# A change to a kernel

A Trainium2 kernel in raw Bass. Each change is traced through the code before it is run; then its result is given, and at the end why.

## The inputs

From the reference program:

~~~python
D_MODEL = 1024
BATCH = 1
SEQ = 1024
DEPTH = 2
DEC_BATCH = 8
DEC_SEQ = 1
PAST_LEN = 512
PAGE_SIZE = 128
N_A_LAYERS = DEPTH // 2
N_B_LAYERS = DEPTH - N_A_LAYERS
CHUNK = 128
CM_EXPAND = 2
CM_WIDTH = CM_EXPAND * D_MODEL
CM_GROUPS = 8
CM_GROUP_DIM = CM_WIDTH // CM_GROUPS
FA_HEAD_DIM = 64
FA_HEADS = D_MODEL // FA_HEAD_DIM
FA_WIDTH = FA_HEADS * FA_HEAD_DIM
Q_BLOCK = 128
DEEPNORM_ALPHA = (2.0 * DEPTH) ** 0.25
DEEPNORM_BETA = (8.0 * DEPTH) ** -0.25
FORGET_BIAS_INIT = 2.0
LN_EPS = 1e-5
kernel_name = 'hybrid_gmlp_fox_yoco_step'
~~~

The reference program's inputs, by name, type and shape:

~~~text
x_prompt: float32 [1, 1024, 1024]
x_sample: float32 [8, 1, 1024]
c_prompt: float32 [1, 1024]
c_sample: float32 [8, 1024]
cache_k: float32 [40, 128, 16, 64]
cache_v: float32 [40, 128, 16, 64]
cache_logf: float32 [40, 128, 16]
page_table: int32 [8, 4]
w_ada: float32 [2, 1024, 3072]
b_ada: float32 [2, 3072]
ln_g: float32 [2, 1024]
ln_b: float32 [2, 1024]
cm_w_in: float32 [1, 1024, 6144]
cm_b_in: float32 [1, 6144]
cm_ln_v_g: float32 [1, 2048]
cm_ln_v_b: float32 [1, 2048]
cm_w_s: float32 [1, 8, 128, 128]
cm_b_s: float32 [1, 8, 128]
cm_w_out: float32 [1, 2048, 1024]
cm_b_out: float32 [1, 1024]
kv_w: float32 [1024, 2064]
kv_b: float32 [2064]
fa_w_in: float32 [1, 1024, 2048]
fa_b_in: float32 [1, 2048]
fa_w_out: float32 [1, 1024, 1024]
fa_b_out: float32 [1, 1024]
~~~

## The kernel

This version passes the check below. Parts that the changes do not touch are left out, as marked.

~~~python
from contextlib import ExitStack
import concourse.bass as bass
from concourse import mybir
F32 = mybir.dt.float32
F32R = mybir.dt.float32r
BF16 = mybir.dt.bfloat16
I32 = mybir.dt.int32
ACT = mybir.ActivationFunctionType
ALU = mybir.AluOpType
AX = mybir.AxisListType
P = 128
D = 1024
KB = D // P
T = 1024
# ... lines 15 to 42 left out
def wait(eng, sem, value):
    if isinstance(value, int) and value <= 0:
        return
    eng.wait_ge(sem, value)
def settle(eng, sem):
    eng.sem_inc(sem, 1)
def trunk(nc, units, w_ada0, w_ada, c_t, x_t, cols_d, ws_t, bs_row, ln_rows, table, cache_k, cache_v, cache_f,
          y_out, ys_out, k_out, v_out, f_out, kqv_s_out, vn_out):
    ctx = ExitStack()
    with ctx:
        sems = {}
        def S(name):
            if name not in sems:
                sems[name] = ctx.enter_context(nc.semaphore(name))
            return sems[name]
# ... lines 58 to 102 left out
        rT = at("rT", [P, KB, T], F32, R3)
# ... lines 104 to 217 left out
        def bank(b):
            return ps[b // 2][:, b % 2, :]
# ... lines 220 to 248 left out
        FA_LOAD = [AGAIN.get(b, b) if half >= 1 and b >= JOINT else b for b, half in FA_ORDER]
        FA_BLOCK = list(range(KB)) + sorted(AGAIN, reverse=True)
        FA_SLOT = [(U_FA + b) % 2 for b in FA_BLOCK]
        FA_PREV = [max([p for p in range(i) if FA_SLOT[p] == FA_SLOT[i]], default=0) for i in range(len(FA_BLOCK))]
        FA_RAW = [(U_FA + i) // 2 + 1 for i in range(KB)]
        for i in range(KB, len(FA_BLOCK)):
            FA_RAW.append(FA_RAW[FA_PREV[i]] + 1)
        FA_FREED = {max(m for m in range(STEPS) if FA_LOAD[m] == FA_PREV[i]): i for i in range(2, len(FA_BLOCK))}
        FIRST_HALF = KB + JOINT
        TILE_AT = {11: 0, 12: 1, 13: 2}
        ACT_TILES = (4, 7)
        TILE_PAIR = (1, 1, 1, 1, 2, 1, 0, 2)
        TILE_AFTER = (0, 1, 2, 3, 0, 4, 0, 5)
        SCORED = 4 * KB
        KIND = (0, 1, 2, 3)
        SCALED = (1, 3)
        ROWS_AT = (3, 2, 2, 2)
        FOLD_AT = (6, 5, 5, 4)
        def v_block(part, kt, h):
            return Vst[:, part, kt, h:h + 2, :].rearrange("p a d -> p (a d)")
        def chunk(c):
            half, kt = (0, c) if c < 4 else (1, c - 4)
            return half, kt, (kt - 4 * half) * P if kt >= 4 * half else 0, (c + half) % 2, kt >= 4 * half
        def peak_out(qt, h):
            return ps[1 + qt % 2][:, h, 0:(qt + 1) * P] if qt < 4 else pair(2 - h)[:, 0:(qt + 1) * P]
        def columns(t):
            return slice(t * P, (t + 1) * P)
        def fa_bank(m):
            return bank(m if m in (2, 3) else m % 2)[:, 0:fa_width(m)]
        def ln_pair(t, n0):
            if n0 == 0:
                return 2 if t == TT - 2 else 1
            return TILE_PAIR[t]
        def x1_columns(t):
            return columns(2 if t == TT - 1 else t % 2)
        def out_parts(bb):
            if bb < KB:
                return [(bank(2 * (bb % 2) + t)[:, 0:TE // 2], t * TE // 2, (t + 1) * TE // 2) for t in range(2)]
            return [(bank(bb % 2)[:, 0:TA - TE], TE, TA)]
# ... lines 288 to 294 stand in the diff
            for t in range(3):
                last = eng_op(t, third(s, t), sb[:, t * TH:(t + 1) * TH], *rest)
            return last
        scr_x = nc.dram_tensor("scr_x", [KB, P, T], F32, kind="Internal").ap()
        scr_c = nc.dram_tensor("scr_c", [H, T], F32, kind="Internal").ap()
        scr_q = nc.dram_tensor("scr_q", [KB, NS, P], F32, kind="Internal").ap()
        scr_k = nc.dram_tensor("scr_k", [NS * NP, P, D], F32, kind="Internal").ap()
        scr_f = nc.dram_tensor("scr_f", [P, NP, NS, H], F32, kind="Internal").ap()
        scr_s = nc.dram_tensor("scr_s", [LATE, P, NS * NP * 2], F32, kind="Internal").ap()
        block = ctx.enter_context(nc.Block())
        @block.sync
        def _(sp):
            def fetch(u, slot):
                if isinstance(u, int) and u in (U_OUT + 1, U_OUT + 2):
                    u = 2 * U_OUT + 3 - u
                sp.dma_start(raw[:, slot, :, :], units[u - WB if isinstance(u, int) and u >= U_AGAIN else u, :, :, :]).then_inc(S(f"raw_in{slot}"), 16)
            sp.dma_start(cT[:, :, :], c_t).then_inc(S("c_in"), 16)
            sp.dma_start(cols[:, :], cols_d).then_inc(S("c_in"), 16)
            def first_ada(q):
                cs = slice(q % 2 * 2 * P, (q % 2 + 1) * 2 * P)
                for g in (q // 2, q // 2 + 2):
                    sp.dma_start(ada_first[:, g, :, cs], w_ada0[:, g, :, cs]).then_inc(S(f"ada_in{q}"), 16)
            def first_x(q):
                sp.dma_start(xT[:, 2 * q:2 * q + 2, :], x_t[:, 2 * q:2 * q + 2, :]).then_inc(S(f"x_in{q}"), 16)
            for q in range(4):
                first_ada(q)
                if q < 2:
                    fetch(q, q)
                first_x(q)
            sp.dma_start(wsT[:, :, :], ws_t).then_inc(S("ws_in"), 16)
            sp.dma_start(bs_b[:, :, :], bs_row.broadcast_to([P, KB, P])).then_inc(S("ws_in"), 16)
            sp.dma_start(ptab[:, :], table).then_inc(S("ws_in"), 16)
            def load(u, slot, i=None):
                wait(sp, S("lo_ready"), u - 1)
                fetch(u, slot)
            with sp.Fori(0, WB // 2 - 1) as i:
                for s in range(2):
                    load(2 * i + 2 + s, s)
            for j in range(1):
# ... lines 334 to 489 left out
        def _(pool):
            g = nc.gpsimd
            g.memset(ident[:, :], 1.0).then_inc(S("pc"), 1)
            g.memset(ones[:, :].bitcast(F32), 1.0).then_inc(S("pc"), 1)
            g.memset(maskb[:, :], MASKED).then_inc(S("pc"), 1)
            g.memset(identb[:, :], 1.0).then_inc(S("pc"), 1)
            g.memset(maskp[:, :], 1.0).then_inc(S("pc"), 1)
            pool.wait_ge(S("pc"), 5)
            for m in (ident, identb):
                g.affine_select(out=m[:, :], in_=m[:, :], compare_op=ALU.is_equal, fill=0.0, base=0,
                                pattern=[[-1, P]], channel_multiplier=1).then_inc(S("pc"), 1)
            g.affine_select(out=maskb[:, :], in_=maskb[:, :], compare_op=ALU.is_gt, fill=0.0, base=0,
                            pattern=[[-1, P]], channel_multiplier=1).then_inc(S("pc"), 1)
            g.affine_select(out=maskp[:, :], in_=maskp[:, :], compare_op=ALU.is_ge, fill=0.0, base=0,
                            pattern=[[-H, NS]], channel_multiplier=1).then_inc(S("pc"), 1)
            pool.wait_ge(S("pc"), 9)
            g.affine_select(out=maskp[:, :], in_=maskp[:, :], compare_op=ALU.is_ge, fill=0.0, base=H - 1,
                            pattern=[[H, NS]], channel_multiplier=-1).then_inc(S("pc"), 1)
            pool.wait_ge(S("ws_in"), 48)
            g.affine_select(out=wsT[:, :, :], in_=wsT[:, :, :], compare_op=ALU.is_ge, fill=0.0, base=0,
                            pattern=[[0, KB], [1, P]], channel_multiplier=-1).then_inc(S("ws_ready"), 1)
            def norm_v(j):
                wait(pool, S("spatial_done"), j)
                pool.wait_ge(S("v_norm"), 1)
                g.tensor_tensor(vcur[:, :, :], V[:, j, :, :], wide(vr[:, :], P), ALU.mult).then_inc(S("vcur_step"), 1)
                pool.wait_ge(S("vcur_step"), 2 * j + 1)
                g.tensor_tensor(vcur[:, :, :], vcur[:, :, :], wide(vnm[:, :], P), ALU.add)\
                    .then_inc(S("vcur_step"), 1)
            pool.wait_ge(S("lo_ready"), 4)
            for b in range(NS):
                for p in range(NP):
                    page = pool.value_load(ptab[0:1, b * NP + p:b * NP + p + 1], min_val=0, max_val=cache_k.shape[0] - 1)
                    pool.dma_start(scr_k[b * NP + p, :, :], cache_k[bass.ds(page, 1), :, :].rearrange("a t f -> (a t) f"))\
                        .then_inc(S("pages_in0"), 16)
                    pool.dma_start(scr_f[:, p, b, :], cache_f[bass.ds(page, 1), :, :].rearrange("a t h -> (a t) h"))\
                        .then_inc(S("pages_in0"), 16)
            pool.wait_ge(S("v_norm"), 1)
            norm_v(0)
            with pool.Fori(1, WB) as j:
                norm_v(j)
            pool.wait_ge(S("vn_s"), 1)
            pool.dma_start(vn_out, vnS[:, :, :]).then_inc(S("vn_out"), 16)
            def store_x(t):
                pool.wait_ge(S("x1f_ready"), t + 1)
                pool.wait_ge(S("x1f_upper"), t + 1)
                pool.dma_start(scr_x[:, :, t * P:(t + 1) * P].rearrange("k p t -> p k t"), x1f[:, :, x1_columns(t)])\
                    .then_inc(S(f"scr_x_out{t % 2}"), 16)
            def x_low(t):
                pool.wait_ge(S("x1_hi"), t + 1)
                g.tensor_tensor(x_lo[:, :, t * P:(t + 1) * P], x1f[:, :, x1_columns(t)],
                                x_hi[:, :, t * P:(t + 1) * P].bitcast(F32), ALU.subtract).then_inc(S("x1_ready"), 1)
            for t in range(TT - 2):
                store_x(t)
                x_low(t)
            x_low(TT - 2)
            store_x(TT - 2)
            store_x(TT - 1)
            def scale(j, q, k0, k1):
                slot = (U_B + q) % 2
                if k0 == 0:
                    pool.wait_ge(S(f"raw_in{slot}"), 16 * (2 * j + (U_B + q) // 2 + 1))
                    if isinstance(j, int) and 4 * j + q == 1:
                        pool.wait_ge(S("hl_used"), U_B)
                    else:
                        pool.wait_ge(S("mm"), 12 * j + 3 * q - 3)
                settle(pool, S("settled"))
                ins = g.tensor_tensor(w_sc[:, slot, k0:k1, :], raw[:, slot, k0:k1, :], wide(one_p[:, k0:k1], P), ALU.mult)
                if k1 == KB:
                    ins.then_inc(S("w_scaled"), 1)
            pool.wait_ge(S("gate_ready"), 1)
            scale(0, 1, 0, KB)
            pool.wait_ge(S("f_step"), 3)
            pool.dma_start(f_out, fp[:, :]).then_inc(S("f_out"), 16)
            pool.wait_ge(S("f_step"), 4)
            pool.dma_start(scr_c, fc[:, :]).then_inc(S("scr_c"), 16)
            pool.wait_ge(S("scr_c"), 16)
            def load_c(j, h):
                pool.dma_start(ckb[:, h, :], scr_c[bass.ds(2 * j + h, 1), :].broadcast_to([P, T])
                               if not isinstance(j, int) else scr_c[2 * j + h:2 * j + h + 1, :].broadcast_to([P, T]))\
                    .then_inc(S(f"ckb_in{h}"), 16)
            def store_k(j):
                pool.wait_ge(S("ev_h"), 6 * j + 2)
                settle(pool, S("settled"))
                pool.dma_start(k_out[j, :, :], kf[:, :]).then_inc(S("k_out"), 16)
            def store_v(j):
                pool.wait_ge(S("ev_h"), 6 * j + 6)
                settle(pool, S("settled"))
# ... lines 577 to 653 left out
        def _(act):
# ... lines 655 to 719 left out
            act_zu(0)
            with act.Fori(1, WB - 1) as j:
                act_zu(j)
            act_zu(WB - 1)
            for k in range(WB):
                if k >= 2:
                    y_high(k)
                if k in SPLIT_AT:
                    u = SPLIT_AT[k]
                    hi(u, u % 2, u // 2 + 1)
            def tile_sums(t):
                n, mean_t, ssq_t = 7 + 3 * ACT_TILES.index(t), lmv[:, t % 2, 0:1], lmv[:, t % 2, 1:2]
                src, spare = halves(pair(ln_pair(t, TT))), y2_rest[:, 6:8, 0:HALF]
                act.wait_ge(S("ln_tr"), TT + t + 1)
                act.wait_ge(S("yo_ready"), t - 1)
                A(spare, src, ACT.Identity, accum_out=mean_t).then_inc(S("act_step"), 1)
                act.wait_ge(S("act_step"), n + 1)
                A(mean_t, mean_t, ACT.Copy, scale=-1.0 / D).then_inc(S("act_step"), 1)
                act.wait_ge(S("act_step"), n + 2)
                A(spare, src, ACT.Square, bias=mean_t, accum_out=ssq_t).then_inc(S("act_step"), 1)
                act.wait_ge(S("act_step"), n + 3)
                A(lr[:, t % 2:t % 2 + 1], ssq_t, ACT.Sqrt, bias=eps_col[:, 0:1], scale=1.0 / D).then_inc(S("ln_sqrt"), 1)
            def sample_rows_act(h):
                act.wait_ge(S("fs_used"), h + 1)
                A(fs_row[:, h * 512:(h + 1) * 512], bank(6 + h), ACT.Copy).then_inc(S("fs_row"), 1)
            def layer_norm_root(t, n0):
                if n0 == 0 or t not in ACT_TILES:
                    act.wait_ge(S("ln_var"), n0 + t + 1 - (sum(a < t for a in ACT_TILES) if n0 else 0))
                    A(lr[:, t % 2:t % 2 + 1], lr[:, t % 2:t % 2 + 1], ACT.Sqrt).then_inc(S("ln_sqrt"), 1)
            def layer_norm_hat(t, n0, dst, free):
                act.wait_ge(S("ln_stat"), n0 + t + 1)
                wait(act, S(free), t - 1)
                src = pair(ln_pair(t, n0))
                A(dst, src.rearrange("p (a b) -> p a b", b=P), ACT.Identity, bias=lnm[:, t % 2:t % 2 + 1], scale=lr[:, t % 2:t % 2 + 1])\
                    .then_inc(S("ln_hat"), 1)
            def x1_back_act(t):
                act.wait_ge(S("ln1_back"), t + 1)
                if 2 <= t < TT - 1:
# ... lines 758 to 764 stand in the diff
            def x1_hi(t):
                act.wait_ge(S("x1f_ready"), t + 1)
                act.wait_ge(S("x1f_upper"), t + 1)
                if t in (0, TE // P):
                    act.wait_ge(S("hl_used"), U_AGAIN if t == 0 else U_F)
                A(x_hi[:, :, t * P:(t + 1) * P], x1f[:, :, x1_columns(t)], ACT.Copy).then_inc(S("x1_hi"), 1)
            def split_hi(j, q):
                u = U_B + 4 * j + q
                slot = (U_B + q) % 2
                if q in SCALED:
                    act.wait_ge(S("w_scaled"), 2 * j + (q + 1) // 2)
                    settle(act, S("settled"))
                    A(w_hi[:, slot, :, :], w_sc[:, slot, :, :], ACT.Copy).then_inc(S("hi_ready"), 1)
                    return
                n = 2 * j + (U_B + q) // 2 + 1
                free = ("hl_used", u - 1) if isinstance(j, int) and 4 * j + q < 2 else ("mm", 12 * j + 3 * q - 3)
                hi(u, slot, n, *free)
            def hat1_act(t):
                layer_norm_hat(t, 0, xhat[:, :, columns(t % 2)], "ln1_back")
            def norm1_act(t):
                layer_norm_root(t, 0)
                hat1_act(t)
            def back1_act(t):
                x1_back_act(t)
                x1_hi(t)
            for bb in range(2 * KB):
                for s in range(2):
                    n = 2 * (bb - KB) + s
                    u = U_OUT + 2 * bb + s + 1
                    if u >= U_BOTH:
                        hi(u, u % 2, u // 2 + 1)
                    if n - 2 in FORWARD_AT:
                        hat1_act(FORWARD_AT[n - 2])
                    if n - 1 in BACK_AT:
                        back1_act(BACK_AT[n - 1])
                    if n - 1 in FORWARD_AT:
                        layer_norm_root(FORWARD_AT[n - 1], 0)
                if bb == 0:
                    act.wait_ge(S("gate_ready"), 1)
                act.wait_ge(S("hl_used"), U_OUT + (2 * bb + 2 if bb else 3))
                wait(act, S("r_ready"), bb)
# ... lines 806 to 812 stand in the diff
            norm1_act(7)
            x1_hi(5)
            back1_act(6)
            back1_act(7)
            def z_tanh(j, half):
                act.wait_ge(S("mm"), 12 * j + half + 11)
                if half == 0:
                    act.wait_ge(S("hbz_ready"), j + 1)
                    act.wait_ge(S("kq_lo"), 4 * j + 2)
                    act.wait_ge(S("k_out"), 16 * j + 16)
                settle(act, S("settled"))
                A(zth[:, half, :], bank(half), ACT.Tanh, bias=hbz2[:, 0:1], scale=0.5).then_inc(S("z_th2"), 1)
            def evac(j, q, half):
                kind = KIND[q]
                src = bank(half)
                cs = slice(half * HALF, half * HALF + HALF)
                act.wait_ge(S("mm"), 1 if isinstance(j, int) and 12 * j + 3 * q + half == 0 else 12 * j + 3 * q + half + 2)
                if q == 0:
                    if isinstance(j, int) and j == 0:
                        act.wait_ge(S("x1_ready"), TT)
                        for t in range(2):
                            act.wait_ge(S(f"scr_x_out{t}"), 16 * TT // 2)
                    wait(act, S("k_out"), 16 * j)
                    wait(act, S("kq_lo"), 4 * j)
                    wait(act, S("zs_done"), 4 * j)
                    dst, bias = kf, col_at("b_kqvz", j)
                elif q == 2:
                    if isinstance(j, int) and j == 0:
                        act.wait_ge(S("scr_c"), 16)
                        act.wait_ge(S("cc_mm"), 1)
                    wait(act, S("v_out"), 16 * j)
                    wait(act, S("vt_done"), j)
                    dst, bias = vT, col_at("b_kqvz", 2 * KB + j)
                else:
                    wait(act, S("kq_lo"), 4 * j)
                    act.wait_ge(S("ev_s"), 4 * j + 2)
                    dst, bias = qf, kqvzS[:, 1, j, 8:9]
                settle(act, S("settled"))
                A(dst[:, cs], src, ACT.Identity, bias=bias).then_inc(S("ev_h"), 1)
            def take_sums(j, half):
                act.wait_ge(S("pv_done"), 24 * j + 8 + 16 * half)
                if isinstance(j, int) and j == 0 and half == 0:
                    act.wait_ge(S("vn_out"), 16)
                wait(act, S("o_step"), 8 * j + 4 * half)
                settle(act, S("settled"))
                A(rc[0:HD, :], bank(6)[HD:P, :], ACT.Copy).then_inc(S("o_sums"), 1)
# ... lines 859 to 1019 left out
        def _(dve):
# ... lines 1021 to 1184 left out
            with dve.Fori(1, WB - 1) as j:
                dve_zu(j)
            dve_zu(WB - 1)
            for k in range(Y_FIRST, WB):
                y_low(k)
            def gates(layer, bname):
                a = 24 * layer + 16
                link(v.tensor_scalar(g1[:, :], mT[:, a:a + 8, 8], 1.0, None, ALU.add))
                v.tensor_scalar(gS[:, :, :], mT[:, a:a + 8, 0:NS], 1.0, None, ALU.add)
                link(v.tensor_tensor(gb[:, :], g1[:, :], col(bname), ALU.mult))
            dve.wait_ge(S("ada0_mm"), 5)
            link(modulation(bank(6)[:, 0:18], 14 + 2 * WB))
            gates(0, "b_out")
            v.tensor_scalar(one_p[:, :], mT[:, 32:40, 8], 1.0, None, ALU.add).then_inc(S("gate_ready"), 1)
            def residual_s(x):
                link(v.tensor_tensor(rS[:, :, :], rS[:, :, :], gS[:, :, :], ALU.mult))
                link(v.scalar_tensor_tensor(rS[:, :, :], x, ALPHA, rS[:, :, :], ALU.mult, ALU.add))
            def tile_stats(t, n0):
                dve.wait_ge(S("ln_tr"), n0 + t + 1)
                for h in range(2):
                    last = v.bn_stats(lst[:, h, :], ps[ln_pair(t, n0)][:, h, :])
                link(last)
                if n0 == 0:
                    wait(dve, S("ln_hat"), t - 1)
                link(v.bn_aggr(lmv[:, t % 2, :], lst[:, :, :].rearrange("p a b -> p (a b)")))
                v.tensor_scalar(lr[:, t % 2:t % 2 + 1], lmv[:, t % 2, 1:2], EPS, None, ALU.add)\
                    .then_inc(S("ln_var"), 1)
            def tile_root(t, n0):
                dve.wait_ge(S("ln_sqrt"), n0 + t + 1)
                link(v.reciprocal(lr[:, t % 2:t % 2 + 1], lr[:, t % 2:t % 2 + 1]))
            def layer_norm_stats(t):
                tile_stats(t, 0)
                tile_root(t, 0)
                v.scalar_tensor_tensor(lnm[:, t % 2:t % 2 + 1], lmv[:, t % 2, 0:1], -1.0, lr[:, t % 2:t % 2 + 1],
                                       ALU.mult, ALU.mult).then_inc(S("ln_stat"), 1)
            def x1_back(t):
                dve.wait_ge(S("ln1_back"), t + 1)
                if 2 <= t < TT - 1:
# ... lines 1223 to 1229 stand in the diff
            def split_lo(j, q):
                (lo_scaled if q in SCALED else lo)(U_B + 4 * j + q, (U_B + q) % 2)
            def decode_in():
                residual_s(xS[:, :, :])
                link(sample_norm(2, rS[:, :, :], KB, "ln_g", 0, "ln_b", x1S[:, :, 0:NS]))
                v.tensor_copy(x1S[:, :, 8], mT[:, 24:32, 8])
                v.tensor_copy(hS[:, :, 8], mT[:, 24:32, 8])
                link(v.tensor_scalar(hS[:, :, 0:NS], mT[:, 32:40, 0:NS], 1.0, None, ALU.add))
                link(v.tensor_tensor(hS[:, :, 0:NS], hS[:, :, 0:NS], x1S[:, :, 0:NS], ALU.mult))
                v.tensor_tensor(hS[:, :, 0:NS], hS[:, :, 0:NS], mT[:, 24:32, 0:NS], ALU.add).then_inc(S("s_in"), 1)
            for bb in range(2 * KB):
                for s in range(2):
                    n = 2 * (bb - KB) + s
                    u = U_OUT + 2 * bb + s + 1
                    if u >= U_BOTH:
                        lo(u, u % 2)
                    if n - 1 in BACK_AT:
                        x1_back(BACK_AT[n - 1])
                    if n - 1 in FORWARD_AT:
                        layer_norm_stats(FORWARD_AT[n - 1])
                b = bb % KB
                dve.wait_ge(S("fg_ready"), bb + 1)
                dve.wait_ge(S(f"xb_in{bb % 2}"), 16 * (bb // 2 + 1))
                c0, c1 = (0, TE) if bb < KB else (TE, T)
                if bb >= KB:
                    v.tensor_scalar(rS[:, b, :], bank(bb % 2)[:, T - TE:TA - TE], col("b_out", b), None, ALU.add)
# ... lines 1256 to 1261 stand in the diff
            layer_norm_stats(7)
            x1_back(5)
            def take_samples(j, q):
                first = isinstance(j, int) and 4 * j + q == 0
                dve.wait_ge(S("mm"), 2 if first else 12 * j + 3 * q + 1)
                settle(dve, S("settled"))
                v.tensor_copy(samp[:, :], bank(4)[:, 0:P] if first else bank(1)[:, 0:P]).then_inc(S("samp_ready"), 1)
            def evac_s(j, q):
                kind = KIND[q]
                dve.wait_ge(S("samp_fold"), 4 * j + q + 1)
                src = bank(5)[:, 0:9] if isinstance(j, int) and 4 * j + q == 0 else bank(1)[:, P:P + 9]
                v.tensor_scalar(kqvzS[:, kind, j, :], src, col_at("b_kqvz", kind * KB + j), None, ALU.add)\
                    .then_inc(S("ev_s"), 1)
                if q == 3:
                    dve.wait_ge(S("ev_s"), 4 * j + 4)
                    wait(dve, S("z_th2"), 2 * j)
                    v.tensor_scalar(hbz2[:, :], kqvzS[:, 3, j, 8:9], 0.5, None, ALU.mult).then_inc(S("hbz_ready"), 1)
            def z_evac(j, half):
                cs = slice(half * HALF, half * HALF + HALF)
                dve.wait_ge(S("z_th2"), 2 * j + half + 1)
                settle(dve, S("settled"))
                if isinstance(j, int) and j == 0:
                    for t in range(2):
                        dve.wait_ge(S(f"scr_x_out{t}"), 16 * TT // 2)
                v.tensor_scalar(y2T[:, j, cs], bank(half), kqvzS[:, 3, j, 8:9], 0.5, ALU.add, ALU.mult).then_inc(S("zs_done"), 1)
            def z_gate(j, half):
                cs = slice(half * HALF, half * HALF + HALF)
                dve.wait_ge(S("zs_done"), 4 * j + 2 * half + 1)
                v.scalar_tensor_tensor(y2T[:, j, cs], zth[:, half, :], 1.0, y2T[:, j, cs], ALU.add, ALU.mult)\
                    .then_inc(S("zs_done"), 1)
            def v_lo(j):
                dve.wait_ge(S("v_hi"), j + 1)
                settle(dve, S("settled"))
                v.tensor_tensor(Vst[:, 1, :, 0:3:2, :], pair(3).rearrange("p (t h d) -> p t h d", t=TT, h=2),
                                Vst[:, 0, :, 0:3:2, :].bitcast(F32), ALU.subtract)\
                    .then_inc(S("v_hl"), 1)
            def kq_low(j, n):
                tile, src = ((KA, kf), (QA, qf))[n]
# ... lines 1300 to 1378 left out
                else:
                    dve.wait_ge(S("arg_ready"), 24 * j + 2 * c)
                v.tensor_tensor(mb[:, :, off:off + P], mb[:, :, off:off + P], over(maskb[:, :], 2), ALU.add)\
                    .then_inc(S("mb_masked"), 1)
            def exponents(j, c):
                half, kt, off, slot, diag = chunk(c)
                if c == 0:
                    mask_block(j, 0)
                if diag:
                    dve.wait_ge(S("mb_masked"), 8 * j + kt + 1)
                for h in range(2):
                    r = (2 * c + h) % 4
                    dve.wait_ge(S("s_done"), 24 * j + 2 * c + h + 1)
                    wait(dve, S("pv_done"), 24 * j + 2 * c + h - 3)
                    if c in (0, 4) and h == 0:
                        dve.wait_ge(S("mb_ready"), 2 * j + half + 1)
                    if c == 0 and h == 0:
                        dve.wait_ge(S("cph_in"), j + 1)
                    settle(dve, S("settled"))
                    v.scalar_tensor_tensor(parg[:, r, off:HALF], ps[1 + slot][:, h, off:HALF], cph[:, h, kt:kt + 1],
                                           mb[:, h, off:HALF], ALU.add, ALU.add).then_inc(S("arg_ready"), 1)
                if c in (0, 1, 2, 7, 8, 9, 10):
                    mask_block(j, c + 1)
            def gate_o(j, half):
                cs = slice(half * HALF, half * HALF + HALF)
                dve.wait_ge(S("pv_done"), 24 * j + 8 + 16 * half)
                dve.wait_ge(S("zs_done"), 4 * j + (2 if isinstance(j, int) and j == KB - 1 and half == 0 else 4))
                settle(dve, S("settled"))
                v.tensor_tensor(y2T[0:HD, j, cs], bank(6)[0:HD, :], y2T[0:HD, j, cs], ALU.mult)
                v.tensor_tensor(y2T[HD:P, j, cs], bank(7)[HD:P, :], y2T[HD:P, j, cs], ALU.mult).then_inc(S("o_step"), 1)
            def invert(j, half, part):
                if part == 0:
                    dve.wait_ge(S("o_sums"), 4 * j + 2 * half + 2)
                    settle(dve, S("settled"))
                ps_ = slice(part * HALF // 2, (part + 1) * HALF // 2)
                v.reciprocal(rc[:, ps_], rc[:, ps_]).then_inc(S("o_step"), 1)
            def divide_o(j, half):
                cs = slice(half * HALF, half * HALF + HALF)
                dve.wait_ge(S("o_step"), 8 * j + 4 * half + 3)
# ... lines 1418 to 1425 stand in the diff
            dve.wait_ge(S("f_mm"), 1)
            v.tensor_scalar(fp[:, 0:HALF], bank(1)[0:H, :], f_bias, None, ALU.add).then_inc(S("f_evac"), 1)
            decode_in()
            dve.wait_ge(S("hl_used"), U_B)
            v.tensor_scalar(fp[:, HALF:T], bank(2)[0:H, :], f_bias, None, ALU.add)
            dve.wait_ge(S("f_mm"), 2)
            v.tensor_scalar(fp[:, T:TA], bank(3)[0:H, H:H + NS], f_bias, None, ALU.add).then_inc(S("f_evac"), 1)
            dve.wait_ge(S("f_evac"), 2)
            v.tensor_scalar(fe[:, :], fp[:, :], -1.0, None, ALU.mult).then_inc(S("f_step"), 1)
            dve.wait_ge(S("f_step"), 1)
            v.tensor_tensor(fe[:, :], fe[:, :], fp[:, :], ALU.max).then_inc(S("f_step"), 1)
            split_lo(0, 1)
            take_samples(0, 0)
            v.memset(f_ones[:, :], 1.0)
            evac_s(0, 0)
            take_samples(0, 1)
            evac_s(0, 1)
            dve.wait_ge(S("act_step"), 7)
            v.scalar_tensor_tensor(fp[:, :], fp[:, :], 0.0, fe[:, :], ALU.min, ALU.subtract).then_inc(S("f_step"), 1)
            dve.wait_ge(S("f_step"), 3)
            v.tensor_copy(fS[:, :], fp[:, T:TA])
            link(v.tensor_tensor_scan(fc[:, :], f_ones[:, :], fp[:, 0:T], 0.0, ALU.mult, ALU.add))
            v.tensor_scalar(fc[:, :], fc[:, :], -1.0 / SCALE, None, ALU.mult).then_inc(S("f_step"), 1)
            split_lo(0, 2)
            dve.wait_ge(S("cc_mm"), 1)
            link(v.tensor_copy(ccol[:, :, :], bank(6)[:, 0:TT * H].rearrange("p (t h) -> p h t", h=H)))
            kq_low(0, 0)
            def phase(j, more, keys):
                later = not isinstance(j, int) or j > 0
                late_keys = keys and not later
                keys = keys and later
                take_samples(j, 2)
                kq_low(j, 1)
                evac_s(j, 2)
                if later:
                    gate_o(j - 1, 1)
                key_decay(j)
                peak(j, 0)
# ... lines 1464 to 1703 left out
        def _(pe):
# ... lines 1705 to 1806 left out
                    last = turn_ada(bank(2)[:, 360:378], j)
                last.then_inc(S("hl_used"), 1)
                if isinstance(j, int) and j == 0:
                    sample_sums(1)
                else:
                    wait(pe, S("ada_ev"), j)
                modulations(j, 0)
                pe.wait_ge(S("vcur_step"), 2 * j + 2)
                wait(pe, S("sgm_ready"), j) if not isinstance(j, int) or j else pe.wait_ge(S("v_stored"), WB)
                g = j // 2 if isinstance(j, int) else None
                for t in range(TT):
                    rhs = wsT[:, g, :] if g is not None else wsT[:, bass.ds(block_zu.g, 1), :].rearrange("p a c -> p (a c)")
                    last = mm(pair(3)[:, t * P:(t + 1) * P], vcur[:, t, :], rhs, start=True, stop=True)
                last.then_inc(S("spatial_done"), 1)
                if not isinstance(j, int) or j:
                    wait(pe, S("u_act"), j)
                else:
                    pe.wait_ge(S("s_var"), 2)
                block_a(U_ZU + 2 * j + 1, 1, 1).then_inc(S("hl_used"), 1)
                modulations(j, 1)
            block_zu(0)
            block_zu(1)
            with pe.Fori(1, WB // 2) as i:
                block_zu.g = i
                for s in range(2):
                    block_zu(2 * i + s)
            def ln_forward(t, src, n0):
                if n0 == 0 and t == TT - 2:
                    pe.wait_ge(S("x1f_ready"), t - 1)
                    pe.wait_ge(S("x1f_upper"), t - 1)
                elif n0:
                    wait(pe, S("ln2_mul"), TILE_AFTER[t])
                else:
                    wait(pe, S("ln_hat"), t - 1 if t == TT - 1 else t)
                if n0 == 0 and t in (0, TE // P):
                    pe.wait_ge(S("r_ready"), KB if t == 0 else 2 * KB)
                for k in range(KB):
                    last = nc.tensor.transpose(pair(ln_pair(t, n0))[:, k * P:(k + 1) * P], src[:, k, t * P:(t + 1) * P], ident[:, :])
                last.then_inc(S("ln_tr"), 1)
            def ln_backward(t):
                pe.wait_ge(S("ln_hat"), t + 1)
                wait(pe, S("x1f_ready"), t - 1)
                wait(pe, S("x1f_upper"), t - 1)
                for k in range(KB):
                    last = nc.tensor.transpose(pair(2 + t % 2)[:, k * P:(k + 1) * P], xhat[:, k, columns(t % 2)], ident[:, :])
                last.then_inc(S("ln1_back"), 1)
            def out_step(bb, k, slot):
                for out, c0, c1 in out_parts(bb):
                    last = three(out, w_hi[:, slot, k % KB, :], w_lo[:, slot, k % KB, :], y_hi[:, k, c0:c1], y_lo[:, k, c0:c1],
                                 k == 0, k == WB - 1)
                return last
            def unit_out(bb, s):
                u = U_OUT + 2 * bb + s
                pe.wait_ge(S("lo_ready"), u + 1)
                for k in range(s * KB, (s + 1) * KB):
                    last = out_step(bb, k, s)
                last.then_inc(S("hl_used"), 1)
            def joint_step(bb, k):
                if k % KB == 0:
                    pe.wait_ge(S("lo_ready"), U_OUT + 2 * (k // KB) + bb + 1)
                if bb == 0:
                    pe.wait_ge(S("y_split"), k + 1)
                last = out_step(bb, k, bb)
                if k % KB == KB - 1:
                    last.then_inc(S("hl_used"), 1)
            pe.wait_ge(S("z_silu"), WB)
            for s in range(2):
                for k in range(s * KB, (s + 1) * KB):
                    joint_step(0, k)
                    if k == LAG:
                        pe.wait_ge(S("u_act"), WB)
                    if k == KB - 1:
                        pe.wait_ge(S("sgm_ready"), WB)
                        turn_ada(bank(6), WB).then_inc(S("ada0_mm"), 1)
                    if k - LAG >= s * KB:
                        joint_step(1, k - LAG)
                for k in range((s + 1) * KB - LAG, (s + 1) * KB):
                    joint_step(1, k)
            for bb in range(2, 2 * KB):
                pe.wait_ge(S("r_ready"), bb - 1)
                for s in range(2):
                    unit_out(bb, s)
                    n = 2 * (bb - KB) + s
                    if n in BACK_AT:
                        ln_backward(BACK_AT[n])
                    if n in FORWARD_AT:
                        ln_forward(FORWARD_AT[n], rT, 0)
            def sample_rows(out, slot, src):
                for k in range(KB):
                    rows = slice(32 * (k % 4), 32 * (k % 4) + 9)
                    last = mm(out[rows, :], src[:, k, :], raw[:, slot, k, :], start=k < 4, stop=k >= 4)
                return last
            def token_step(out, slot, half, k):
                cs = slice(half * HALF, half * HALF + HALF)
# ... lines 1901 to 1922 stand in the diff
            for k in range(KB):
                if k in (2, 5):
                    sample_sum(2, k // 4)
                last = token_step(bank(2), 0, 1, k)
            last.then_inc(S("hl_used"), 1)
            pe.wait_ge(S("f_evac"), 1)
            for k in range(KB):
                if k == 2:
                    pe.wait_ge(S("s_in"), 1)
                    pe.wait_ge(S("f_w"), 1)
                    for n in range(KB):
                        last = mm(bank(3)[0:H, H:H + 9], samp[:, n * H:(n + 1) * H], x1S[:, n, :], start=n == 0, stop=n == KB - 1)
                    last.then_inc(S("f_mm"), 1)
                if k == 4:
                    sample_rows(bank(4)[:, 0:P], 1, x1S).then_inc(S("mm"), 1)
                last = token_step(bank(1), 1, 1, k)
            last.then_inc(S("mm"), 1)
            pe.wait_ge(S("samp_ready"), 1)
            mm(bank(5)[:, 0:9], samp[:, :], fold4[:, :], start=True, stop=True).then_inc(S("samp_fold"), 1)
            def step(j, q, n):
                slot = (U_B + q) % 2
                half, k = divmod(n, KB)
                if n == 0:
                    wait(pe, *((S("zs_done"), 4 * j - 3) if q == 0 else (S("ev_h"), 6 * j + 2 * q - 1)))
                    pe.wait_ge(S("lo_ready"), U_B + 4 * j + q + 1)
                if n == ROWS_AT[q]:
                    wait(pe, *((S("zs_done"), 4 * j - 1) if q == 0 else (S("ev_h"), 6 * j + 2 * q)))
                    last = sample_rows(bank(1)[:, 0:P], slot, hS if q in SCALED else x1S)
                    last.then_inc(S("mm"), 1)
                if n == FOLD_AT[q]:
                    pe.wait_ge(S("samp_ready"), 4 * j + q + 1)
                    mm(bank(1)[:, P:P + 9], samp[:, :], fold4[:, :], start=True, stop=True).then_inc(S("samp_fold"), 1)
                if n == KB:
                    pe.wait_ge(S("ev_s"), 4 * j + q + 1)
                last = token_step(bank(half), slot, half, k)
                if k == KB - 1:
                    last.then_inc(S("mm"), 1)
            def transpose_vt(j):
                pe.wait_ge(S("ev_h"), 6 * j + 6)
# ... lines 1962 to 2178 left out
            for m in range(STEPS):
# ... lines 2180 to 2196 left out
                if m in TILE_AT:
                    if TILE_AT[m] == 0:
                        pe.wait_ge(S("r2_ready"), FIRST_HALF)
                    ln_forward(TILE_AT[m], r2T, TT)
# ... lines 2201 to 2207 left out
                if m == 14:
                    ln_forward(3, r2T, TT)
                if m == 15:
# ... lines 2211 to 2215 left out
                    ln_forward(4, r2T, TT)
                    ln_forward(5, r2T, TT)
# ... lines 2218 to 2223 left out
            ln_forward(6, r2T, TT)
            ln_forward(7, r2T, TT)
# ... lines 2226 to 2301 left out
~~~

## The check

Each version is built for the chip and then run in the instruction-level simulator with its race detector on. The run must end, and the outputs must be finite and agree with the reference within bounds. A version can fail by a data race, a semaphore race, a deadlock, NaN or inf, wrong values, a read of memory that it has not written, or a refusal by the build. The simulator fills memory that was never written with NaN and refuses most reads of bytes that still belong to an earlier tile. The race detector takes semaphore waits and drains, with what follows from them, as order. Queue order serves between TensorE's matmuls and transposes, except in the row-tile case below; on another engine it does not order a compute instruction's write after an earlier compute instruction's read, whatever the distance. It also counts as data races, when nothing orders them, two engines on one PSUM bank and 32-partition quadrant, reads included; two matmuls from different row tiles of one tiling mode into one bank and quadrant; and two Pool instructions in which different Q7 cores both read or both write the same 16 partitions, the cores being counted from each operand's start partition. A wait on an engine's compute instruction covers its earlier compute instructions. Most reads of SBUF or PSUM bytes last written under another tensor's name are refused, padding included.

## Change 1, to the kernel above

~~~diff
--- before.py
+++ after.py
@@ -288,7 +288,8 @@
         Y_FIRST = 5
         SPLIT_AT = {1: U_OUT + 1, 9: U_OUT + 2, 12: U_OUT + 3}
         FORWARD_AT = {0: 0, 2: 1, 5: 2, 8: 3, 11: 4}
-        BACK_AT = {2: 0, 5: 1, 8: 2, 11: 3, 14: 4}
+        BACK_AT = {2: 0, 5: 1, 8: 2, 11: 3, 15: 4}
+        X1_SPLIT = (4, 4, 4, 4, 4, 6, 6, 6)
         def third(s, t):
             return bank(3 * s + t)[:, 0:TH]
         def thirds(eng_op, s, sb, *rest):
@@ -758,7 +759,7 @@
                     act.wait_ge(S(f"scr_x_out{t % 2}"), 16 * (t // 2))
                     act.wait_ge(S("x1_hi"), t - 1)
                     act.wait_ge(S("x1_ready"), t - 1)
-                for k in range(KB // 2, KB):
+                for k in range(X1_SPLIT[t], KB):
                     last = A(x1f[:, k, x1_columns(t)], pair(2 + t % 2)[:, k * P:(k + 1) * P], ACT.Identity,
                              bias=col("ln_b", k), scale=col("ln_g", k))
                 last.then_inc(S("x1f_upper"), 1)
@@ -806,7 +807,9 @@
                 for out, c0, c1 in out_parts(bb):
                     last = A(fg[:, c0:c1], out, ACT.Identity, bias=gb[:, bb % KB:bb % KB + 1], scale=g1[:, bb % KB:bb % KB + 1])
                 last.then_inc(S("fg_ready"), 1)
+            x1_back_act(4)
             split_hi(0, 0)
+            x1_hi(4)
             norm1_act(5)
             norm1_act(6)
             x1_back_act(5)
@@ -1223,7 +1226,7 @@
                     dve.wait_ge(S(f"scr_x_out{t % 2}"), 16 * (t // 2))
                     dve.wait_ge(S("x1_hi"), t - 1)
                     dve.wait_ge(S("x1_ready"), t - 1)
-                for k in range(KB // 2):
+                for k in range(X1_SPLIT[t]):
                     last = v.tensor_scalar(x1f[:, k, x1_columns(t)], pair(2 + t % 2)[:, k * P:(k + 1) * P],
                                            col("ln_g", k), col("ln_b", k), ALU.mult, ALU.add)
                 last.then_inc(S("x1f_ready"), 1)
@@ -1256,6 +1259,7 @@
                 v.scalar_tensor_tensor(rT[:, b, c0:c1], xb[:, bb % 2, c0:c1], ALPHA, fg[:, c0:c1], ALU.mult, ALU.add)\
                     .then_inc(S("r_ready"), 1)
             dve.wait_ge(S("r_ready"), 2 * KB)
+            x1_back(4)
             layer_norm_stats(5)
             layer_norm_stats(6)
             split_lo(0, 0)
@@ -1418,8 +1422,8 @@
                 v.tensor_tensor(y2T[:, j, cs], y2T[:, j, cs], rc[:, :], ALU.mult).then_inc(S("o_step"), 1)
             f_bias = cols[0:H, COLS["b_f"][0]:COLS["b_f"][0] + 1]
             x1_back(6)
+            x1_back(7)
             v.tensor_copy(samp[:, :].rearrange("p (k c) -> p k c", k=KB), raw[:, U_F % 2, :, 0:H]).then_inc(S("f_w"), 1)
-            x1_back(7)
             dve.wait_ge(S("x1_hi"), TT)
             v.tensor_tensor(x_lo[:, :, T - P:T], x1f[:, :, x1_columns(TT - 1)], x_hi[:, :, T - P:T].bitcast(F32), ALU.subtract)\
                 .then_inc(S("x1_ready"), 1)
@@ -1901,22 +1905,23 @@
                 return three(out, w_hi[:, slot, k, :], w_lo[:, slot, k, :], x_hi[:, k, cs], x_lo[:, k, cs],
                              k == 0, k == KB - 1)
             ln_forward(5, rT, 0)
-            ln_forward(6, rT, 0)
             pe.wait_ge(S("lo_ready"), U_F + 1)
             pe.wait_ge(S("x1_ready"), TT // 2)
-            for k in range(KB // 2):
+            token_step(bank(1), 0, 0, 0)
+            ln_forward(6, rT, 0)
+            for k in range(1, 4):
                 token_step(bank(1), 0, 0, k)
             ln_forward(7, rT, 0)
             ln_backward(5)
-            for k in range(KB // 2, KB):
+            for k in range(4, 6):
+                token_step(bank(1), 0, 0, k)
+            ln_backward(6)
+            for k in range(6, KB):
                 last = token_step(bank(1), 0, 0, k)
             last.then_inc(S("f_mm"), 1)
-            ln_backward(6)
+            ln_backward(7)
             pe.wait_ge(S("lo_ready"), U_B + 1)
-            for k in range(2):
-                token_step(bank(0), 1, 0, k)
-            ln_backward(7)
-            for k in range(2, KB):
+            for k in range(KB):
                 last = token_step(bank(0), 1, 0, k)
             last.then_inc(S("mm"), 1)
             pe.wait_ge(S("x1_ready"), TT)
~~~

### Trace

1. Hunks in order.
- H1: `BACK_AT` key 14 becomes 15 for tile 4; new `X1_SPLIT = (4, 4, 4, 4, 4, 6, 6, 6)`.
- H2: ACT `x1_back_act` reads `pair(2 + t % 2)` blocks `X1_SPLIT[t]..7`, writes `x1f`, increments `x1f_upper`.
- H3: ACT gains `x1_back_act(4)` and `x1_hi(4)` around `split_hi(0, 0)`.
- H4: DVE `x1_back` reads blocks `0..X1_SPLIT[t]-1` of the same pair, increments `x1f_ready`.
- H5: DVE gains `x1_back(4)` after the loop.
- H6: DVE `x1_back(7)` moves ahead of the `samp` copy (`f_w`).
- H7: PE reorders `ln_forward(6)`, `ln_backward(6)`, `ln_backward(7)` among the `token_step` groups in `bank(1)` and `bank(0)`.

2. H1, H3, H5: is tile 4 handled exactly once per engine? n = 2*(bb-8)+s, and the last trip bb=15, s=1 gives n=15.
- PE tests `n in BACK_AT`, so `ln_backward(4)` now runs at n=15, once.
- ACT and DVE test `n - 1 in BACK_AT`; key 15 needs n=16, which never occurs. The explicit `x1_back_act(4)`, `x1_hi(4)` and `x1_back(4)` replace those calls.
- Tiles 0 to 3 (keys 2, 5, 8, 11) are unchanged. The totals of `x1f_ready`, `x1f_upper`, `x1_hi` and `ln1_back` stay 8, in tile order.

3. Can the tile-4 waits be met?
- `ln_backward(4)` waits `ln_hat>=5` (ACT `hat1_act(4)` at n-2=11, n=13) and `x1f_*>=3`, all produced inside the loop.
- DVE `x1_back(4)` waits `ln1_back>=5`, `scr_x_out0>=32`, `x1_hi>=3`, `x1_ready>=3`. Pool's `store_x(2)` and `x_low(2)` supply these from tile-2 work only.
- `x1_hi(4)` waits `x1f_ready>=5` from the new DVE call, which precedes `split_lo(0, 0)` and needs nothing from ACT after the loop.
- `TE` is left out, so whether the `hl_used >= U_F` wait applies at t=4 is not printed. ACT reaches `x1_hi(4)` later than before.

4. H7: does moving `ln_forward(6)` behind `x1_ready >= 4` and `lo_ready >= U_F+1` close a cycle?
- `x1_ready>=4` is `x_low(3)`, which needs `x1_hi>=4` from inside the loop.
- `lo_ready >= U_F+1` is the new danger. DVE's order after the loop is `x1_back(4)`, `layer_norm_stats(5)`, `layer_norm_stats(6)`, `split_lo(0, 0)`. `layer_norm_stats(6)` waits `ln_tr>=7`, which is `ln_forward(6)`.
- `split_lo(0, 0)` serves unit `U_B`, awaited as `lo_ready >= U_B+1`.
- The loop's last `lo(u)` has u = `U_OUT`+2*15+1+1 = `U_OUT`+32. The later line `hl_used >= U_B` after the second f half suggests `U_F` = `U_B`-1 = `U_OUT`+32, produced inside the loop. The constants are left out; on that reading no cycle forms.
- `ln_forward(6)` waits `x1f_*>=5`, supplied by the new tile-4 calls, which come first on both engines.

5. Rest of the PE order.
- `ln_forward(7)` waits `ln_hat>=6` from `norm1_act(5)`. `ln_backward(5)` waits the same count.
- `ln_backward(6)` waits `ln_hat>=7`: `norm1_act(6)` needs `ln_stat>=7` and `ln1_back>=5`, both earlier.
- `ln_backward(6)` writes pair 2, which `ln_forward(6)` filled (`ln_pair(6, 0)` = 2). Hat 6 has read it, and the DVE statistics precede hat 6 through `ln_stat`. That closes the overwrite.
- `ln_backward(7)` waits `ln_hat>=8` and `x1f_*>=6`. It now precedes `lo_ready >= U_B+1`. ACT runs `x1_back_act(5)` then `norm1_act(7)`; DVE runs `split_lo(0, 0)`, `layer_norm_stats(7)`, `x1_back(5)`. `split_hi(0, 0)` waits `hl_used >= U_B-1`, the last out unit. All are reachable.
- The `bank(1)` group covers k = 0, 1-3, 4-5, 6-7, each once. The interleaved transposes write pairs 1, 2 and 3, that is banks 2 to 7, so their flags leave bank 1's written-bits alone.
- `token_step(bank(1), 0, 0, 0)` now comes before `ln_forward(6)`. Bank 1 was last read by ACT's `fg` evacuation and DVE's `rS` read for bb=15. `ln_forward(5)` waits `r_ready >= 16` only if `TE // P` is 5; `FORWARD_AT` ending at tile 4 and `x1_hi` fit that value, but it is not printed.

6. H6: the `samp` copy reads `raw` and writes `samp`; `x1_back(7)` writes `x1f` columns 2. They share no bytes. PE waits `f_w>=1` much later, and `ln_backward(7)` does not depend on `f_w`.

7. H2 and H4, tiles 0 to 4: which banks does each engine read? `bank(b)` is `ps[b // 2][:, b % 2, :]`, and `sample_rows_act` copies `bank(6 + h)` into 512 columns. A pair is two banks over 1024 fp32 columns, addressed `k * P`. Blocks 0-3 (columns 0-511) lie in the first bank and blocks 4-7 in the second. With split 4, DVE reads the first bank only and ACT the second only.

8. Tile 5, split 6, pair 3 (banks 6 and 7).
- DVE reads k=0..5: columns 0-511 in bank 6 and columns 512-767 in bank 7.
- ACT reads k=6, 7: columns 768-1023, bank 7. Both span all 128 partitions.
- DVE's waits: `ln1_back>=6`, `scr_x_out1>=32`, `x1_hi>=4`, `x1_ready>=4`. ACT's waits in `x1_back_act(5)` are the same four. Neither waits on `x1f_ready` or `x1f_upper`.
- Could an earlier or indirect wait order them? DVE runs `layer_norm_stats(7)` before `x1_back(5)`, and its `tile_root` waits `ln_sqrt>=8`. That increment comes from `layer_norm_root(7, 0)` in `norm1_act(7)`, which follows `x1_back_act(5)` on ACT. A wait on an engine's compute instruction covers its earlier compute instructions, so ACT's bank-7 reads finish before DVE's. Tile 5 is ordered.

9. Tile 6, pair 2 (banks 4 and 5). DVE reads blocks 4, 5 in bank 5; ACT reads blocks 6, 7 in bank 5.
- ACT's order: `norm1_act(7)`, `x1_hi(5)`, `x1_back_act(6)`, `x1_hi(6)`.
- ACT before its reads: `x1_hi(5)` waits `x1f_ready>=6`, which covers DVE only through `x1_back(5)`. Then `ln1_back>=7`, `scr_x_out0>=48` (store of tile 4), `x1_hi>=5`, `x1_ready>=5`. None follows DVE's `x1_back(6)`.
- DVE runs `x1_back(5)` and then `x1_back(6)`; the lines between are function definitions, partly left out. Its waits are `ln1_back>=7` and tile-4 counts. `ln_backward(6)` waits `ln_hat>=7` and `x1f_*>=5`, all before ACT's tile-6 reads.
- So both engines are released by `ln1_back>=7` and read bank 5 in all four quadrants unordered. The Trainium skill, "PSUM — Partial Sum Buffer", states that a ScalarE read and a VectorE read in one bank and quadrant collide even on disjoint columns. The check counts this as a data race.

10. Tile 7, pair 3, bank 7. With t = TT-1 each engine waits only `ln1_back>=8`. ACT's `x1_hi(6)` covers DVE through `x1_back(6)` only. `ln_backward(7)` covers ACT through hat 7 and `x1f_upper>=6`. DVE blocks 4, 5 and ACT blocks 6, 7 again share a bank with no order.

11. Weighing. The counts balance and no printed wait cycle forms; the cycle of step 4 would need `U_F` to come from a DVE call after the loop, which the printed arithmetic does not support. The missing order in bank 5 for tile 6 holds on every schedule and is met first, followed by bank 7 for tile 7. The forecast is a data race in the form of a PSUM bank conflict between ACT and DVE.

Verdict before the run: it fails with a data race (chance of passing: 4 in 100).

### Result

The version failed with a data race.

~~~text
PsumBankConflict: PSUM bank conflict (core 0): Activation READ(bank45) and the earlier DVE READ(bank45) both use PSUM bank 5, partitions 0-31, and nothing orders them: the earlier instruction is DVE instruction #527 and engine Activation is only synchronized with DVE instructions through #521.
Prior Instruction I-4438 : DVE TensorScalarPtr out=[dt.float32@x1f_80_set+5160:[[8256, 128], [1, 128]]] in=[dt.float32@bank45_set+640:[[1024, 128], [1, 128]], dt.float32@cols_132_set+150:[[241, 128], [1, 1]], dt.float32@cols_132_set+166:[[241, 128], [1, 1]]] op0=AluOpType.mult reverse0=False op1=AluOpType.add reverse1=False apply_transpose=False is_tensor_scalar_addr=False is_scalar_tensor_tensor=False is_tensor_tensor_scan=False negate_second_output=False  update:S[x1f_ready]++1
Current Instruction I-2772 : ACT Activation wait:S[x1_ready]>=5 out=[dt.float32@x1f_80_set+6192:[[8256, 128], [1, 128]]] in=[dt.float32@bank45_set+768:[[1024, 128], [1, 128]], dt.float32@cols_132_set+167:[[241, 128], [1, 1]], dt.float32@cols_132_set+151:[[241, 128], [1, 1]], 0] func=ActivationFunctionType.Identity 
~~~

## Trying a fix

Step 9 found it: DVE #527 reads `bank45` at 640 (block 5), ACT at 768 (block 6), both bank 5; #521 ends `x1_back(5)`. Tile 7 repeats it. ACT needs `x1f_ready>=t+1` before tiles 6 and 7; at tile 5 that wait would deadlock against `ln_sqrt>=8`.

~~~diff
--- before.py
+++ after.py
@@ -760,4 +760,6 @@
                     act.wait_ge(S("x1_hi"), t - 1)
                     act.wait_ge(S("x1_ready"), t - 1)
+                if t > 5:
+                    act.wait_ge(S("x1f_ready"), t + 1)
                 for k in range(X1_SPLIT[t], KB):
                     last = A(x1f[:, k, x1_columns(t)], pair(2 + t % 2)[:, k * P:(k + 1) * P], ACT.Identity,
~~~

The wait puts ACT's shared-bank reads after the DVE's in tiles 6 and 7, and the split stays. `x1_back(6)` and `x1_back(7)` need only `ln1_back` and tile-4 counts, none produced by ACT's reads of those tiles, so no printed cycle forms. Tile 5 keeps its order through `ln_sqrt`. The risk is a later fault hidden by this one, in the reordered PE tail or in left-out lines. Chance of passing: 88 in 100.

The patched version passed the check.

The run confirms that the wait on `x1f_ready` orders tiles 6 and 7 and that nothing else fails; the patched version was not run on a chip. It cures the fault and keeps the 6/2 split, but gives up the overlap of ACT's and DVE's reads in these two tiles. A split at `KB // 2` for both tiles in `X1_SPLIT` would be another place to mend, and would keep that overlap, but it would take back the 6/2 split there; it was not run.

## Why change 1 failed

The deciding rule is in the message and in the Trainium skill, "PSUM — Partial Sum Buffer", which agree: two engines need an order on one bank and quadrant, even for reads of disjoint columns. Before the change the `KB // 2` split kept each engine in its own bank.

By that page, such reads overlapping in time on a chip raise `PSUM_COLLISION` and mostly return wrong data (not run).

The trace in hindsight. Step 3 is wrong in one detail: of the four waits of `x1_back(4)`, Pool supplies only `scr_x_out0` and `x1_ready`; `ln1_back` comes from PE and `x1_hi` from ACT, and all can still be met. Steps 7 and 9 decided the case and hold. Step 8's order for tile 5 through `ln_sqrt>=8` holds too: the patched version adds nothing at tile 5 and passed.

Steps 3, 4 and 5 rested on left-out constants (`TE`, `U_F`, `U_B`). The patched version leaves the reordered PE lines as they were and ran to the end, so the cycle feared in step 4 does not form.

Step 10's second conflict, tile 7 in bank 7, was not reported by a run: the first one ended at tile 6, and the patched version orders both tiles.

To carry over. When a change moves the column split of a PSUM read shared between ScalarE and VectorE, convert the split to banks of 512 fp32 columns. If both engines then touch one bank and quadrant, check tile by tile that a wait orders them.
